# A change to a kernel

A Trainium2 kernel in Tile. Each change is traced through the code before it is run; then its result is given, and at the end why.

## The inputs

From the reference program:

~~~python
D_MODEL = 1024
BATCH = 1
SEQ = 2048
DEPTH = 1
N_MIXERS = 2
N_MEM = 256
MIX_WIDTH = D_MODEL
MEM_HEADS = 4
MEM_WIDTH = MIX_WIDTH // 4
MEM_HEAD_DIM = MEM_WIDTH // MEM_HEADS
MAIN_WIDTH = MIX_WIDTH - MEM_WIDTH
MLA_HEADS = 12
QK_NOPE = 64
QK_ROPE = 32
V_HEAD = MAIN_WIDTH // MLA_HEADS
Q_LORA = (3 * D_MODEL) // 8
KV_LORA = D_MODEL // 4
ROPE_THETA = 10000.0
Q_BLOCK = 128
FNET_GROUPS = 4
FNET_GROUP_DIM = MAIN_WIDTH // FNET_GROUPS
EPS = 1e-6
MLA_IN = Q_LORA + KV_LORA + QK_ROPE + MEM_WIDTH + MIX_WIDTH
FNET_IN = MAIN_WIDTH + MEM_WIDTH + MIX_WIDTH
kernel_name = "hybrid_mla_fnet_memory_encoder"
_drawn_inputs = setup_inputs
def setup_inputs(seed: int = 0) -> dict:
    key = jax.random.key(seed)
    ks = jax.random.split(key, 24)
    f32 = jnp.float32
    def w(k, shape, fan_in):
        return jax.random.normal(k, shape, f32) * (fan_in ** -0.5)
    def gain(k, n):
        return 1.0 + 0.02 * jax.random.normal(k, (n,), f32)
    x = jax.random.normal(ks[0], (BATCH, SEQ, D_MODEL), f32)
    mem = jax.random.normal(ks[1], (BATCH, N_MEM, D_MODEL), f32)
    offsets = jax.random.randint(ks[2], (BATCH, 1), 0, 1024, dtype=jnp.int32)
    positions = (jnp.arange(SEQ, dtype=jnp.int32)[None, :] + offsets).astype(jnp.int32)
    return {
        "x": x,
        "mem": mem,
        "positions": positions,
        "norm_g_l0": gain(ks[3], D_MODEL),
        "w_in_l0": w(ks[4], (D_MODEL, MLA_IN), D_MODEL),
        "q_norm_g_l0": gain(ks[5], Q_LORA),
        "kv_norm_g_l0": gain(ks[6], KV_LORA),
        "w_uq_l0": w(ks[7], (Q_LORA, MLA_HEADS * (QK_NOPE + QK_ROPE)), Q_LORA),
        "w_ukv_l0": w(ks[8], (KV_LORA, MLA_HEADS * (QK_NOPE + V_HEAD)), KV_LORA),
        "mem_norm_g_l0": gain(ks[9], D_MODEL),
        "w_mem_kv_l0": w(ks[10], (D_MODEL, 2 * MEM_WIDTH), D_MODEL),
        "w_out_l0": w(ks[11], (MIX_WIDTH, D_MODEL), MIX_WIDTH),
        "norm_g_l1": gain(ks[12], D_MODEL),
        "w_in_l1": w(ks[13], (D_MODEL, FNET_IN), D_MODEL),
        "w_fnet_l1": w(ks[14], (FNET_GROUPS, FNET_GROUP_DIM, FNET_GROUP_DIM), FNET_GROUP_DIM),
        "mem_norm_g_l1": gain(ks[15], D_MODEL),
        "w_mem_kv_l1": w(ks[16], (D_MODEL, 2 * MEM_WIDTH), D_MODEL),
        "w_out_l1": w(ks[17], (MIX_WIDTH, D_MODEL), MIX_WIDTH),
        "final_norm_g": gain(ks[18], D_MODEL),
    }
def setup_inputs(seed=0):
    import zlib
    import numpy as np
    out = dict(_drawn_inputs(seed))
    spreads = {}
    factors = {'norm_g_l0': 8.0,
     'q_norm_g_l0': 8.0,
     'kv_norm_g_l0': 8.0,
     'mem_norm_g_l0': 8.0,
     'final_norm_g': 2.903}
    for name, (base, spread) in spreads.items():
        noise = np.random.default_rng([zlib.crc32(name.encode()), seed]).standard_normal(out[name].shape)
        drawn = base * np.exp(spread * noise) if base else spread * noise
        out[name] = __import__('jax').numpy.asarray(drawn.astype(out[name].dtype))
    for name, factor in factors.items():
        out[name] = (out[name] * factor).astype(out[name].dtype)
    return out
~~~

## The kernel

This version passes the check below. Parts that the changes do not touch are left out, as marked.

~~~python
from contextlib import ExitStack
import concourse.bass as bass
import concourse.tile as tile
from concourse import mybir
from concourse.masks import make_identity
from concourse._compat import with_exitstack
F16 = mybir.dt.float16
F32 = mybir.dt.float32
BF16 = mybir.dt.bfloat16
I32 = mybir.dt.int32
AF = mybir.ActivationFunctionType
ALU = mybir.AluOpType
AX = mybir.AxisListType
PSUM = bass.MemoryType.PSUM
P = 128
SEQ = 2048
DM = 1024
NT = SEQ // P
NK = DM // P
NMEM = 256
HEADS = 12
NPAIR = HEADS // 2
NOPE = 64
ROPE = 32
QKD = NOPE + ROPE
VD = 64
MHEADS = 4
QL = 384
KVL = 256
NW1 = QL + KVL + ROPE
QMEM = 256
GATE = 1024
EPS = 1e-6
CH = 512
NCH = SEQ // CH
TPC = CH // P
WS = 64.0
IWS = 1.0 / WS
XS = 16.0
XW = 1.0 / (XS * WS)
BS = 1.0 / 16.0
STATS = {7: (9, 10), 8: (11, 12), 9: (13, 14), 10: (15,)}
MEM_POINTS = (1, 3, 6, 10)
PREP_POINTS = (2, 5, 8)
WO_AT = [(40 + (8 + 8 * i) // 16, (8 + 8 * i) % 16, f, i) for i in range(8) for f in (0, 1)]
WO_AT += [(43 + (24 + 6 * i) // 16, (24 + 6 * i) % 16, f, i) for i in range(8) for f in (0, 2)]
LN16 = 2.772588722239781
SC_MLA = 1.0 / float(96.0 ** 0.5)
SC_MEM = 1.0 / 8.0
MROW = 64.0
INV_FREQ = [1.0, 0.5623413324356079, 0.3162277638912201, 0.17782793939113617,
            0.10000000149011612, 0.05623412877321243, 0.03162277862429619, 0.017782794311642647,
            0.009999999776482582, 0.005623413249850273, 0.003162277862429619, 0.0017782794311642647,
            0.0010000000474974513, 0.000562341301701963, 0.0003162277862429619, 0.00017782794020604342]
PI = 3.141592653589793
TWO_PI_PARTS = [6.28125, 0.0019354820251464844, -1.7484555314695172e-07]
MAGIC = 12582912.0
@with_exitstack
def kernel_body(ctx: ExitStack, tc: tile.TileContext, a, out: bass.AP):
    nc = tc.nc
    x = a["x"][0]
    mem = a["mem"][0]
    outf = out[0]
    w_in = a["w_in_l0"]
    sb = ctx.enter_context(tc.tile_pool(name="sb", bufs=1))
    ps = ctx.enter_context(tc.tile_pool(name="ps", bufs=1, space=PSUM))
    TAGS = {"hg": 17, "K": 8, "V": 4, "W1": 8, "x": 4, "cn": 4, "st": 4, "sm": 2,
            "sc": 3, "m": 3, "pv": 2}
    cnt = [0]
    def T(tag, shape, dt):
        cnt[0] += 1
        return sb.tile(shape, dt, tag=tag, bufs=TAGS[tag], name=f"{tag}_{cnt[0]}")
    def PT(tag):
        cnt[0] += 1
        return ps.tile([P, 512], F32, tag=tag, bufs=TAGS[tag], name=f"ps_{tag}_{cnt[0]}")
    strict = [False]
    def mm(o, lhsT, rhs, start, stop):
        ins = nc.tensor.matmul(o, lhsT, rhs, start=start, stop=stop, skip_group_check=True)
        if strict[0]:
            tc.keep_in_program_order(ins)
        return ins
    def transpose(o, i):
        ins = nc.tensor.transpose(o, i, ident)
        if strict[0]:
            tc.keep_in_program_order(ins)
    def stt(o, i0, s, i1, op0, op1):
        nc.vector.scalar_tensor_tensor(out=o, in0=i0, scalar=s, in1=i1, op0=op0, op1=op1)
    def tsc(o, i, s1, s2, op0, op1):
        nc.vector.tensor_scalar(out=o, in0=i, scalar1=s1, scalar2=s2, op0=op0, op1=op1)
    def acopy(o, i, scale=1.0):
        nc.scalar.activation(o, i, AF.Copy, scale=scale)
    def evac_hilo(hi, lo, p, scale=1.0):
        acopy(hi, p, scale)
        if scale == 1.0:
            nc.vector.tensor_tensor(lo, p, hi, op=ALU.subtract)
        else:
            stt(lo, p, scale, hi, ALU.mult, ALU.subtract)
    mhalf = sb.tile([P, 1], F32, name="mhalf")
    nc.gpsimd.memset(mhalf, -0.5)
    warm = T("st", [P, 1], F32)
    nc.scalar.activation(warm, mhalf, AF.Sin)
    ident = sb.tile([P, P], F32, name="ident")
    make_identity(nc, ident)
    ident16 = sb.tile([P, P], F16, name="ident16")
    nc.vector.tensor_copy(ident16, ident)
    ctab = sb.tile([P, NT, 16], F32, name="ctab")
    stab = sb.tile([P, NT, 16], F32, name="stab")
    cqT = sb.tile([P, 2, 3, SEQ], F16, tag="cq", bufs=1, name="cqT")
    ckvT = sb.tile([P, 2, 2, SEQ], F16, tag="ckv", bufs=1, name="ckvT")
    def load(o, i):
        tc.keep_in_program_order(nc.sync.dma_start(o, i))
    def rsqrt(v, r, t):
        nc.gpsimd.tensor_tensor(r, v, mhalf, op=ALU.pow)
        stt(t, v, r, r, ALU.mult, ALU.mult)
        tsc(t, t, -0.5, 1.5, ALU.mult, ALU.add)
        nc.vector.tensor_tensor(r, r, t, op=ALU.mult)
    def rms_rows(src, junk, n, scale=1.0):
        st = T("st", [P, 4], F32)
        nc.scalar.activation(junk, src, AF.Square, scale=scale, accum_out=st[:, 0:1])
        tsc(st[:, 1:2], st[:, 0:1], 1.0 / n, EPS, ALU.mult, ALU.add)
        rsqrt(st[:, 1:2], st[:, 2:3], st[:, 3:4])
        return st[:, 2:3]
    def row_norm(xn):
        hT = T("hg", [P, 2, NK, P], F16)
        r = rms_rows(xn, hT[:, 0].rearrange("p k t -> p (k t)").bitcast(BF16), DM)
        nc.vector.tensor_scalar(out=xn, in0=xn, scalar1=r, scalar2=None, op0=ALU.mult)
        return hT
    def row_T(xn, hT, scale=1.0):
        for hf in range(2):
            pt = PT("m")
            for k in range(4):
                kk = hf * 4 + k
                transpose(pt[:, k * P:(k + 1) * P], xn[:, kk * P:(kk + 1) * P])
            p3 = pt.rearrange("p (k t) -> p k t", k=4)
            evac_hilo(hT[:, 0, hf * 4:hf * 4 + 4, :], hT[:, 1, hf * 4:hf * 4 + 4, :], p3, scale)
    def split_w(hi, lo, src, s=WS):
        acopy(hi, src, s)
        stt(lo, src, s, hi, ALU.mult, ALU.subtract)
    def rope(t1, t2, c, s, pa, pb, pc):
        nc.gpsimd.tensor_tensor(pa, t1, c, op=ALU.mult)
        nc.gpsimd.tensor_tensor(pb, t2, s, op=ALU.mult)
        nc.gpsimd.tensor_tensor(pc, t1, s, op=ALU.mult)
        nc.gpsimd.tensor_tensor(t1, pa, pb, op=ALU.subtract)
        nc.gpsimd.tensor_tensor(pa, t2, c, op=ALU.mult)
        nc.gpsimd.tensor_tensor(t2, pa, pc, op=ALU.add)
    gcol = sb.tile([P, 2 * NK], F32, name="gcol")
    nc.sync.dma_start(gcol, a["gcols"])
    xts = {}
    def load_xT(t):
        xts[t] = T("x", [P, DM], F32)
        load(xts[t], a["xT"][t])
    W1s = []
    def load_w1(k):
        wf = T("hg", [P, NW1], F32)
        nc.sync.dma_start(wf, w_in[k * P:(k + 1) * P, 0:NW1])
        W1s.append(wf)
# ... lines 157 to 168 left out
    rt = sb.tile([P, NT, 2], F32, name="rt")
    def stats(t):
        xs = T("K", [P, DM], F32)
        load(xs, x[t * P:(t + 1) * P, :])
        r = rms_rows(xs, xs, DM)
        for i, c in enumerate((XW, 0.5 * XW)):
            nc.gpsimd.tensor_scalar(out=rt[:, t, i:i + 1], in0=r, scalar1=c, scalar2=None, op0=ALU.mult)
# ... lines 176 to 198 left out
    def w1_hi(k):
        acopy(W1[k][:, 0, :], W1s[k], gcol[:, k:k + 1])
    def w1_lo(k):
        stt(W1[k][:, 1, :], W1s[k], gcol[:, k:k + 1], W1[k][:, 0, :], ALU.mult, ALU.subtract)
    Wg = [None] * NK
    Wm = [T("V", [P, 4, 2, QMEM], F16) for _ in range(2)]
    def load_w2(k):
        wf = T("hg", [P, GATE], F32)
        load(wf, w_in[k * P:(k + 1) * P, NW1 + QMEM:NW1 + QMEM + GATE])
        wt = T("K", [P, 2, GATE], F16)
        split_w(wt[:, 0, :], wt[:, 1, :], wf, gcol[:, k:k + 1])
        Wg[k] = wt
    def load_wm(j):
        wf = T("hg", [P, 4, QMEM], F32)
        load(wf, w_in[j * 512:(j + 1) * 512, NW1:NW1 + QMEM].rearrange("(k p) c -> p k c", p=P))
        for i in range(4):
            split_w(Wm[j][:, i, 0, :], Wm[j][:, i, 1, :], wf[:, i, :], gcol[:, j * 4 + i:j * 4 + i + 1])
    def gemm3(o, hT, wget, fill=None):
        for k in range(NK):
            if fill is not None and k % 2 == 1:
                fill()
            whi, wlo = wget(k)
            mm(o, hT[:, 1, k, :], whi, k == 0, False)
            mm(o, hT[:, 0, k, :], wlo, False, False)
            mm(o, hT[:, 0, k, :], whi, False, k == NK - 1)
# ... lines 224 to 226 left out
    def x_hi(t):
        if t not in xts:
            load_xT(t)
        hTs[t] = T("hg", [P, 2, NK, P], F16)
        ins = nc.scalar.activation(hTs[t][:, 0].rearrange("p k t -> p (k t)"), xts[t], AF.Copy, scale=XS)
        if t > 1:
            tc.keep_in_program_order(ins)
    def x_lo(t):
        h2 = hTs[t].rearrange("p a k t -> p a (k t)")
        stt(h2[:, 1], xts.pop(t), XS, h2[:, 0], ALU.mult, ALU.subtract)
    def split_x(t):
        x_hi(t)
        x_lo(t)
    NB = KVL + ROPE
    def mm1a(pp, hT, k, which, xl, wl, st, sp):
        w = W1[k][:, wl]
        if which == 0:
            mm(pp[0][:, 0:QL], hT[:, xl, k, :], w[:, 0:QL], st, sp)
        else:
            mm(pp[1][:, 0:NB], hT[:, xl, k, :], w[:, QL:NW1], st, sp)
    def gemm1a(pp, hT, which):
        for k in range(NK):
            mm1a(pp, hT, k, which, 1, 0, k == 0, False)
            mm1a(pp, hT, k, which, 0, 1, False, False)
            mm1a(pp, hT, k, which, 0, 0, False, k == NK - 1)
    def start1a():
        pps = {}
        def part(t, k, xl, wl):
            for w in range(2):
                mm1a(pps[t], hTs[t], k, w, xl, wl, k == 0 and xl == wl == 0, k == NK - 1 and wl == 1)
        for k in range(NK):
            w1_hi(k)
            if k < 2:
                x_hi(k)
                pps[k] = (PT("sc"), PT("pv"))
                x_lo(k)
            w1_lo(k)
            if k == 1:
                part(1, 0, 0, 0)
                part(1, 0, 1, 0)
                part(1, 0, 0, 1)
            for xl, wl in ((0, 0), (1, 0), (0, 1)):
                for t in range(min(k + 1, 2)):
                    part(t, k, xl, wl)
        return pps
    def phase1a(t, pp=None):
        if pp is None:
            pp = (PT("sc"), PT("pv"))
# ... lines 275 to 292 left out
        sm = T("sm", [P, 3, 16], F32)
# ... lines 294 to 310 left out
    def load_mem(m):
        xts["m%d" % m] = T("hg", [P, DM], F32)
        load(xts["m%d" % m], mem[m * P:(m + 1) * P, :])
    def load_wmem(j):
# ... lines 315 to 320 left out
        wms.append(wt)
    def wsl(k, hl, lo, n):
        return wms[k // 2][:, hl, k % 2, lo:lo + n]
    def mem_k(i):
# ... lines 325 to 344 left out
        pv = PT("sc")
# ... lines 346 to 348 left out
    gates = [None] * NT
    mems = []
    qmem = {}
    def phase1b(t, fill, after_q):
        hT = hTs[t]
        pQ = PT("sc")
# ... lines 355 to 359 left out
        for n in range(2):
# ... lines 361 to 363 left out
            if n == 0:
                qm = T("W1", [NOPE + 1, MHEADS, 2, P], F16)
                nc.gpsimd.memset(qm[NOPE:NOPE + 1, :, :, :], 0.0)
                pt = PT("m")
                for i in range(2):
                    transpose(pt[:, i * P:(i + 1) * P], qn[:, i * P:(i + 1) * P])
                for j in range(2):
                    evac_hilo(qm[0:NOPE, j::2, 0, :], qm[0:NOPE, j::2, 1, :],
                              pt[j * 64:(j + 1) * 64, 0:2 * P].rearrange("p (i t) -> p i t", i=2))
                qmem[t] = qm
                mems.extend(mem_steps(t))
            g = gt[:, nsl]
            th = T("cn", [P, 512], F32)
            nc.scalar.activation(th, pg, AF.Tanh, scale=rt[:, t, 1:2])
            tsc(g, pg, rt[:, t, 0:1], 0.0, ALU.mult, ALU.min)
            nc.scalar.activation(g, g, AF.Exp)
            nc.scalar.activation(th, th, AF.Abs)
            stt(g, pg, rt[:, t, 1:2], g, ALU.mult, ALU.mult)
            stt(g, th, 1.0, g, ALU.add, ALU.mult)
        gates[t] = gt
    class Group:
        pass
    def max_steps(g):
        steps = []
        nkb = max(1, g.nkeys // 512)
        w = min(512, g.nkeys)
        g.mcol = None
        def part(qt, kb):
            def f():
                if g.mcol is None:
                    g.mcol = T("st", [P, TPC, nkb], F32)
                pm = PT("m")
                mm(pm[:, 0:w], g.qhi[0:g.kd, qt * P:(qt + 1) * P], g.khi(kb * w, w), True, True)
                nc.vector.tensor_reduce(g.mcol[:, qt, kb:kb + 1], pm[:, 0:w], axis=AX.X, op=ALU.max)
            return f
        def fin():
            mr = T("st", [P, TPC], F32)
            if nkb > 1:
                nc.vector.tensor_reduce(mr, g.mcol, axis=AX.X, op=ALU.max)
            else:
                nc.vector.tensor_copy(mr, g.mcol.rearrange("p a b -> p (a b)"))
            mh = T("st", [P, TPC], F16)
            tsc(mh, mr, 1.0 / MROW, -LN16 / (g.scale * MROW), ALU.mult, ALU.add)
            pr = PT("m")
            for qt in range(TPC):
                mm(pr[g.dim:g.dim + 1, qt * P:(qt + 1) * P], mh[:, qt:qt + 1], ident16, qt == 0, qt == TPC - 1)
            acopy(g.qhi[g.dim:g.dim + 1, :], pr[g.dim:g.dim + 1, :])
        for qt in range(TPC):
            for kb in range(nkb):
                steps.append(part(qt, kb))
        steps.append(fin)
        return steps
    ucount = [0]
    def scores(g, u):
        s = PT(g.sctag)
        kl = g.klo(u * P, P)
        kh = g.khi(u * P, P)
        kh1 = g.khi(u * P, P, g.dim + 1 - g.kd)
        mm(s, kl, g.qhi[0:g.kd, :], True, False)
        mm(s, kh, g.qlo[0:g.kd, :], False, False)
        mm(s, kh1, g.qhi[0:g.dim + 1, :], False, True)
        phl, pf = g.alloc()
        if pf is None:
            pf = s
        cast = g.last and u % 2 == 0
        if not cast:
            nc.scalar.activation(phl[:, 0, :], s, AF.Exp, scale=g.scale)
        nc.scalar.activation(pf, s, AF.Exp, scale=g.scale)
        if cast:
            nc.vector.tensor_copy(phl[:, 0, :], pf)
        eng = nc.gpsimd if (g.pool_every and ucount[0] % g.pool_every == 0) else nc.vector
        ucount[0] += 1
        eng.tensor_tensor(phl[:, 1, :], pf, phl[:, 0, :], op=ALU.subtract)
        g.p[u] = phl
    def pv(g, u):
        if u == 0:
            g.pv = [PT(g.pvtag), PT(g.pvtag)]
        phl = g.p.pop(u)
        last = u == g.nkeys // P - 1
        vl, vh = g.v(u)
        W = 2 * VD + 1
        for qt in range(TPC):
            o = g.pv[qt // 2]
            b = (qt % 2) * W
            mm(o[:, b:b + W], phl[:, 0, qt * P:(qt + 1) * P], vl, u == 0 and qt % 2 == 0, False)
            mm(o[:, b + VD:b + W], phl[:, 1, qt * P:(qt + 1) * P], vh, False, last)
    def norm_pair(o3):
        sm = T("sm", [P, 2, VD], F32)
        rc = T("st", [P, 2, 1], F32)
        acopy(sm, o3[:, :, 0:VD])
        nc.vector.reciprocal(rc, o3[:, :, 2 * VD:2 * VD + 1])
        nc.vector.tensor_tensor(sm, o3[:, :, VD:2 * VD], sm, op=ALU.add)
        return [(j, sm[:, j, :], rc[:, j, :]) for j in range(2)]
    def evac(g):
        W = 2 * VD + 1
        for i in range(2):
            o3 = g.pv[i][:, 0:2 * W].rearrange("p (q w) -> p q w", q=2)
            for j, sm, r in norm_pair(o3):
                gs = gates[g.c * TPC + i * 2 + j][:, g.col:g.col + VD]
                stt(gs, sm, r, gs, ALU.mult, ALU.mult)
    LAG = 3
    class Stream:
        def __init__(self):
            self.pending = []
        def unit(self, g, u):
            scores(g, u)
            self.pending.append((g, u))
            if len(self.pending) > LAG:
                self.pop()
        def pop(self):
            g, u = self.pending.pop(0)
            pv(g, u)
            if u == g.nkeys // P - 1:
                evac(g)
        def flush(self):
            while self.pending:
                self.pop()
    stream = Stream()
    mtile = []
    def mem_steps(t):
        q = qmem.pop(t)
        st = {}
        W = 2 * VD + 1
        def kt(h, hl, o, n):
            return kmem[0][0:NOPE + 1, h // 2, h % 2, hl, o:o + n]
        def mx():
            mc = T("st", [P, MHEADS], F32)
            for i in range(2):
                pm = PT("m")
                for j in range(2):
                    h = 2 * i + j
                    mm(pm[:, j * NMEM:(j + 1) * NMEM], q[0:NOPE + 1, h, 0, :], kt(h, 0, 0, NMEM), j == 0, True)
                nc.vector.tensor_reduce(mc[:, 2 * i:2 * i + 2], pm.rearrange("p (j k) -> p j k", j=2),
                                        axis=AX.X, op=ALU.max)
            mh = T("st", [P, MHEADS], F16)
            tsc(mh, mc, 1.0 / MROW, -LN16 / (SC_MEM * MROW), ALU.mult, ALU.add)
            st["mh"] = mh
        def fin():
            pr = PT("m")
            for h in range(MHEADS):
                mm(pr[NOPE:NOPE + 1, h * P:(h + 1) * P], st["mh"][:, h:h + 1], ident16, h == 0, h == MHEADS - 1)
            acopy(q[NOPE:NOPE + 1, :, 0, :], pr[NOPE:NOPE + 1, :].rearrange("p (h t) -> p h t", h=MHEADS))
        def sc():
            if not mtile:
                mtile.append(T("V", [P, 2, 2, CH], F16))
            for u in range(2):
                s = PT("pv" if t < NT - 1 else "m")
                for h in range(MHEADS):
                    o = s[:, h * P:(h + 1) * P]
                    mm(o, kt(h, 1, u * P, P), q[:, h, 0, :], h == 0, False)
                    mm(o, kt(h, 0, u * P, P), q[:, h, 1, :], False, False)
                    mm(o, kt(h, 0, u * P, P), q[:, h, 0, :], False, True)
                ph = mtile[0][:, u]
                nc.scalar.activation(ph[:, 0, :], s, AF.Exp, scale=SC_MEM)
                nc.scalar.activation(s, s, AF.Exp, scale=SC_MEM)
                nc.vector.tensor_tensor(ph[:, 1, :], s, ph[:, 0, :], op=ALU.subtract)
        def pvs():
            for i in range(2):
                o = PT("pv" if t < NT - 1 else "m")
                for j in range(2):
                    h = 2 * i + j
                    b = j * W
                    for u in range(2):
                        ph = mtile[0][:, u]
                        mm(o[:, b:b + W], ph[:, 0, h * P:(h + 1) * P], vmem[0][:, u, h, :], u == 0 and j == 0, False)
                        mm(o[:, b + VD:b + W], ph[:, 1, h * P:(h + 1) * P], vmem[0][:, u, h, VD:W], False, u == 1)
                o3 = o[:, 0:2 * W].rearrange("p (q w) -> p q w", q=2)
                for j, sm, r in norm_pair(o3):
                    col = HEADS * VD + (2 * i + j) * VD
                    gs = gates[t][:, col:col + VD]
                    stt(gs, sm, r, gs, ALU.mult, ALU.mult)
        return [mx, fin, sc, pvs]
    upool = []
    uidx = [0]
    def mla_alloc():
        if not upool:
            upool.extend(T("K", [P, 1024], F32) for _ in range(4))
        tl = upool[uidx[0] % 4]
        uidx[0] += 1
        return tl[:, 0:512].bitcast(F16).rearrange("p (a b) -> p a b", a=2), tl[:, 512:1024]
    Kt = {}
    Vt = {}
    Qt = {}
    Wp = {}
    Ws = {}
    def load_wp(p):
        su = T("cn", [P, 3, 2 * QKD], F32)
        nc.sync.dma_start(su, a["wuq"][p].rearrange("(k p) c -> p k c", p=P))
        sk = T("cn", [P, 2, 2 * P], F32)
        nc.sync.dma_start(sk, a["wukv"][p].rearrange("(k p) c -> p k c", p=P))
        Ws[p] = (su, sk)
    def prep_w(p):
        if p not in Ws:
            load_wp(p)
        su, sk = Ws.pop(p)
        wu = T("W1", [P, 2, 3, 2 * QKD], F16)
        split_w(wu[:, 0], wu[:, 1], su)
        wk = T("W1", [P, 2, 2, 2 * P], F16)
        split_w(wk[:, 0], wk[:, 1], sk)
        Wp[p] = (wu, wk)
    def alloc_k(p):
        ktag = "x" if p % 2 == 0 else "K"
        Kt[p] = [[T(ktag, [P, SEQ], F16) for _ in range(2)] if p or hd else list(krT) for hd in range(2)]
        for hd in range(2):
            hi, lo = Kt[p][hd]
            if hi is not krT[0]:
                nc.sync.dma_start(hi[NOPE:QKD, :], krT[0][NOPE:QKD, :])
                nc.sync.dma_start(lo[NOPE:QKD, :], krT[1][NOPE:QKD, :])
            nc.gpsimd.memset(hi[QKD:QKD + 1, :], -MROW)
        krT[0], krT[1] = Kt[p][0]
    def alloc_v(p):
        Vt[p] = [T("V", [P, NT, 2 * VD + 1], F16) for _ in range(2)]
        for hd in range(2):
            nc.gpsimd.memset(Vt[p][hd][:, :, 2 * VD:2 * VD + 1], 1.0 / BS)
    def prep_k(p, c):
        wk = Wp[p][1]
        pk = PT("m")
        sl = slice(c * CH, (c + 1) * CH)
        for k in range(2):
            whi = wk[:, 0, k, 0:P]
            wlo = wk[:, 1, k, 0:P]
            mm(pk, wlo, ckvT[:, 0, k, sl], k == 0, False)
            mm(pk, whi, ckvT[:, 1, k, sl], False, False)
            mm(pk, whi, ckvT[:, 0, k, sl], False, k == 1)
        for hd in range(2):
            hi, lo = Kt[p][hd]
            evac_hilo(hi[0:NOPE, sl], lo[0:NOPE, sl], pk[hd * 64:(hd + 1) * 64, :], IWS)
    def prep_v(p, c):
        wk = Wp[p][1]
        pk = PT("m")
        for i in range(4):
            t = c * 4 + i
            ts_ = slice(t * P, (t + 1) * P)
            for k in range(2):
                vhi = wk[:, 0, k, P:2 * P]
                vlo = wk[:, 1, k, P:2 * P]
                o = pk[:, i * P:(i + 1) * P]
                mm(o, ckvT[:, 1, k, ts_], vhi, k == 0 and i == 0, False)
                mm(o, ckvT[:, 0, k, ts_], vlo, False, False)
                mm(o, ckvT[:, 0, k, ts_], vhi, False, k == 1)
        p4 = pk.rearrange("p (i h d) -> p i h d", i=4, h=2)
        for hd in range(2):
            v = Vt[p][hd]
            evac_hilo(v[:, c * 4:c * 4 + 4, VD:2 * VD], v[:, c * 4:c * 4 + 4, 0:VD], p4[:, :, hd, :], IWS)
    def prep_q_steps(p, c):
        hold = {}
        sl = slice(c * CH, (c + 1) * CH)
        NP = 2 * NOPE
        RP = 2 * ROPE
        def rope_nat():
            wu = Wp[p][0]
            pq = PT("m")
            for i in range(TPC):
                ts_ = slice((c * TPC + i) * P, (c * TPC + i + 1) * P)
                o = pq[:, i * RP:(i + 1) * RP]
                for k in range(3):
                    mm(o, cqT[:, 1, k, ts_], wu[:, 0, k, NP:], k == 0 and i == 0, False)
                    mm(o, cqT[:, 0, k, ts_], wu[:, 1, k, NP:], False, False)
                    mm(o, cqT[:, 0, k, ts_], wu[:, 0, k, NP:], False, k == 2)
            W = TPC * RP
            qn = T("cn", [P, W + 3 * P], F32)
            acopy(qn[:, 0:W], pq[:, 0:W], IWS)
            q4 = qn[:, 0:W].rearrange("p (t h d) -> p t h d", t=TPC, h=2)
            pa, pb, pc = [qn[:, W + n * P:W + (n + 1) * P].rearrange("p (t h f) -> p t h f", t=TPC, h=2)
                          for n in range(3)]
            t0 = c * TPC
            cs = ctab[:, t0:t0 + TPC, :].unsqueeze(2).to_broadcast([P, TPC, 2, 16])
            sn = stab[:, t0:t0 + TPC, :].unsqueeze(2).to_broadcast([P, TPC, 2, 16])
            rope(q4[:, :, :, 0:16], q4[:, :, :, 16:32], cs, sn, pa, pb, pc)
            hold["q"] = qn
        def nope():
            wu = Wp[p][0]
            pq = PT("m")
            for k in range(3):
                mm(pq, wu[:, 1, k, 0:NP], cqT[:, 0, k, sl], k == 0, False)
                mm(pq, wu[:, 0, k, 0:NP], cqT[:, 1, k, sl], False, False)
                mm(pq, wu[:, 0, k, 0:NP], cqT[:, 0, k, sl], False, k == 2)
            for hd in range(2):
                qt = T("W1", [QKD + 1, 2, CH], F16)
                evac_hilo(qt[0:NOPE, 0, :], qt[0:NOPE, 1, :], pq[hd * NOPE:(hd + 1) * NOPE, :], IWS)
                Qt[(p, hd, c)] = qt
        def tr():
            pq = PT("m")
            for i in range(TPC):
                transpose(pq[0:RP, i * P:(i + 1) * P], hold["q"][:, i * RP:(i + 1) * RP])
            for hd in range(2):
                qt = Qt[(p, hd, c)]
                evac_hilo(qt[NOPE:QKD, 0, :], qt[NOPE:QKD, 1, :], pq[hd * ROPE:(hd + 1) * ROPE, :])
        return [rope_nat, nope, tr]
    def mla_group(p, hd, c):
        g = Group()
        g.kd = QKD
        g.c, g.col = c, (p * 2 + hd) * VD
        g.nkeys, g.dim, g.scale = SEQ, QKD, SC_MLA
        hi, lo = Kt[p][hd]
        g.khi = lambda o, n, e=0: hi[0:QKD + e, o:o + n]
        g.klo = lambda o, n: lo[0:QKD, o:o + n]
        qt = Qt[(p, hd, c)]
        g.qhi, g.qlo = qt[:, 0, :], qt[:, 1, :]
        g.v = lambda u: (Vt[p][hd][:, u, :], Vt[p][hd][:, u, VD:2 * VD + 1])
        g.p = {}
        g.pool_every = 1 if (p, hd, c) == (0, 0, 0) else 3
        g.last = (p, hd, c) == (NPAIR - 1, 1, NCH - 1)
        g.pvtag, g.sctag = "pv", "sc"
        g.alloc = mla_alloc
        return g
    krT[:] = [T("x", [P, SEQ], F16), T("x", [P, SEQ], F16)]
    mnorm = {}
    pps = start1a()
    split_x(2)
    make_tables()
    stats(0)
    stats(1)
    for t in range(NT):
        i = t + 3 if t < 3 else t + 1
        if i not in hTs and i < NT:
            split_x(i)
        phase1a(t, pps.get(t))
        for i in STATS.get(t, (t + 2,) if t < 7 else ()):
            stats(i)
        if t in (1, 2):
# ... lines 685 to 687 left out
        if t in (3, 4):
            hTs["m%d" % (t - 3)] = mnorm[t - 3]
            row_T(xts.pop("m%d" % (t - 3)), mnorm[t - 3])
        if 2 <= t <= 5:
            load_wmem(t - 2)
# ... lines 693 to 703 left out
    point = [0]
    def fill():
        i = point[0] % 12
        point[0] += 1
        if mems and i in MEM_POINTS:
            mems.pop(0)()
        elif todo and i in PREP_POINTS:
            todo.pop(0)()
    first = {}
    def first_max():
        first["g"] = mla_group(0, 0, 0)
        todo.extend(max_steps(first["g"]))
    strict[0] = True
    for t in range(NT):
        after_q = lambda: None
        if t == NT - 1:
            after_q = lambda: (alloc_v(0), todo.extend([lambda c=c: prep_v(0, c) for c in range(NCH)]))
        phase1b(t, fill, after_q)
        if t == 0:
            post1a(NT - 1)
            alloc_k(0)
            prep_w(0)
            todo.extend([lambda c=c: prep_k(0, c) for c in range(NCH)] + prep_q_steps(0, 0))
            todo.append(first_max)
    for s in todo:
        s()
    strict[0] = False
    order = [(p, hd, c) for p in range(NPAIR) for c in range(NCH) for hd in range(2)]
    cur = first["g"]
    wot = []
    wob = {}
    wo_in = a["w_out_l0"]
    raw = {}
    def load_wo(i):
        j, n = i // 2, i % 2
        r = []
        for b in range(2):
            t = T("cn", [P, 2, 256], F32)
            rows = wo_in[(j + 4 * b) * P:(j + 4 * b + 1) * P, :].rearrange("p (b c) -> p b c", b=2)
            nc.sync.dma_start(t, rows[:, :, n * 256:(n + 1) * 256])
            r.append(t)
        raw[i] = r
    def wo_hilo(hi, lo, src, eng):
        if eng is nc.scalar:
            tc.keep_in_program_order(nc.scalar.activation(hi, src, AF.Copy, scale=WS))
            acopy(src, src, WS)
            nc.gpsimd.tensor_tensor(lo, src, hi, op=ALU.subtract)
            return
        else:
            tc.keep_in_program_order(eng.tensor_scalar(out=hi, in0=src, scalar1=WS, scalar2=None, op0=ALU.mult))
        stt(lo, src, WS, hi, ALU.mult, ALU.subtract)
    def wo_diff(i):
        j, n = i // 2, i % 2
        r1, r2 = raw.pop(i)
        if not wot:
            wot.extend(T("x", [P, 2, 2, 512], F16) for _ in range(4))
            wob["t"] = sb.tile([P, 4, 2, 2, 512], F16, tag="ckv", bufs=1, name="wob_t")
        sub = lambda o, x0, x1: nc.gpsimd.tensor_tensor(o, x0, x1, op=ALU.subtract)
        tc.keep_in_program_order(sub(r1[:, 0], r1[:, 1], r1[:, 0]))
        sub(r1[:, 1], r2[:, 1], r1[:, 1])
        sub(r2[:, 1], r2[:, 1], r1[:, 0])
        sub(r2[:, 0], r2[:, 0], r2[:, 1])
        nsl = slice(n * 256, (n + 1) * 256)
        wo_hilo(wot[j][:, 0, :, nsl], wot[j][:, 1, :, nsl], r1, nc.gpsimd)
        wo_hilo(wob["t"][:, j, 0, :, nsl], wob["t"][:, j, 1, :, nsl], r2, nc.scalar)
    def wo_base(i):
        j, n = i // 2, i % 2
        r1, r2 = raw.pop(i)
        if "b" not in wob:
            wob["b"] = sb.tile([P, 4, 2, 3, 512], F16, tag="cq", bufs=1, name="wob_b")
        w = wob["b"]
        nsl = slice(n * 256, (n + 1) * 256)
        wo_hilo(w[:, j, 0, 0, nsl], w[:, j, 1, 0, nsl], r1[:, 0], nc.gpsimd)
        wo_hilo(w[:, j, 0, 1:3, nsl], w[:, j, 1, 1:3, nsl], r2, nc.gpsimd)
    def wo(name, k, hl):
        if name in ("T1", "T3"):
            return wot[k][:, hl, ("T1", "T3").index(name), :]
        if name in ("T4", "T2"):
            return wob["t"][:, k, hl, ("T4", "T2").index(name), :]
        return wob["b"][:, k, hl, ("B11", "B21", "B22").index(name), :]
    for gi, (p, hd, c) in enumerate(order):
        fill = [[] for _ in range(16)]
        j = gi % 8
        if hd == 0:
            np_, nc_ = (p, c + 1) if c < NCH - 1 else (p + 1, 0)
            if p == NPAIR - 1 and c:
                np_, nc_ = p, c + 2
        if hd == 0 or gi == len(order) - 7:
            if hd:
                np_, nc_ = p, 2
            if np_ < NPAIR and nc_ < NCH:
                st = prep_q_steps(np_, nc_)
                for u, s in zip((3, 6, 11), st):
                    fill[u].append(s)
        if gi == 0:
            for n, s in enumerate(mems):
                fill[3 * n].append(s)
        if p + 1 < NPAIR:
            if j == 0:
                fill[8].append(lambda p=p: prep_w(p + 1))
                fill[12].append(lambda p=p: (alloc_k(p + 1), alloc_v(p + 1)))
            if j in (1, 3):
                for n, u in ((0, 3), (1, 11)):
                    fill[u].append(lambda p=p, cc=(j // 2) * 2 + n: prep_k(p + 1, cc))
            if j in (5, 7):
                for n, u in ((0, 3), (1, 11)):
                    fill[u].append(lambda p=p, cc=((j - 4) // 2) * 2 + n: prep_v(p + 1, cc))
        for g, u, f, i in WO_AT:
            if g == gi:
                fill[u].append(lambda f=f, i=i: (load_wo, wo_diff, wo_base)[f](i))
        if gi + 1 < len(order):
            hold = {}
            def mk(n, key):
                def f():
                    if "g" not in hold:
                        hold["g"] = mla_group(*key)
                        hold["s"] = max_steps(hold["g"])
                    hold["s"][n]()
                return f
            for n in range(16):
                fill[(n * 13) // 16 if True else n].append(mk(n, order[gi + 1]))
            fill[14].append(mk(16, order[gi + 1]))
        for u in range(16):
            stream.unit(cur, u)
            for s in fill[u]:
                s()
        if gi + 1 < len(order):
            cur = hold["g"]
    stream.flush()
    gf = T("V", [P, DM], F32)
    nc.scalar.dma_start(gf, a["final_norm_g"].partition_broadcast(P))
    SC = IWS / BS
    ops = {}
    def branch_T(i):
        o = {}
        g1, g2 = gates[2 * i], gates[2 * i + 1]
        def tr(src, h):
            pt = PT("m")
            for k in range(4):
                transpose(pt[:, k * P:(k + 1) * P], src[:, (h * 4 + k) * P:(h * 4 + k + 1) * P])
            return pt
        def hilo(name, p, dst, eng):
            hi, lo = dst[:, 0:4 * P], dst[:, 4 * P:8 * P]
            acopy(hi, p)
            eng.tensor_tensor(lo, p, hi, op=ALU.subtract)
            o[name] = dst
        def comb(x0, x1, op, out=None):
            t = out if out is not None else T("cn", [P, 512], F32)
            nc.vector.tensor_tensor(t, x0, x1, op=op)
            return t
        half = T("hg", [P, 2, 8 * P], F16)
        a11 = tr(g1, 0)
        hilo("A11", a11, half[:, 0], nc.vector)
        a21 = tr(g2, 0)
        a22 = tr(g2, 1)
        s3 = T("cn", [P, 512], F32)
        acopy(s3, a21)
        s1 = comb(s3, a22, ALU.add)
        s2 = comb(s1, a11, ALU.subtract)
        hilo("S2", s2, T("W1", [P, 8 * P], F16), nc.gpsimd)
# ... lines 864 to 868 left out
        def rest():
            a12 = tr(g1, 1)
            hilo("A12", a12, half[:, 1], nc.vector)
            s4 = comb(a12, s2, ALU.subtract)
            hilo("S4", s4, T("W1", [P, 8 * P], F16), nc.gpsimd)
        return rest
    chain = [None]
    def prod(*args):
        if chain[0] is None or args[1]:
            chain[0] = prod_mm(*args)
        else:
            with tc.issue_after(chain[0].ins):
                chain[0] = prod_mm(*args)
    def prod_mm(ps_, i, an, wn, start, stop, cols=slice(0, 512)):
        at = ops[i][an]
        o = ps_[:, cols]
# ... lines 885 to 892 left out
    L, R = slice(0, 512), slice(512, DM)
    def finish(t, y, junk):
        r = rms_rows(y, junk, DM)
        stt(y, y, r, gf, ALU.mult, ALU.mult)
        nc.sync.dma_start(outf[t * P:(t + 1) * P, :], y)
    branch_T(0)()
    for i in range(NT // 2):
        strict[0] = i > 0
        t0, t1 = 2 * i, 2 * i + 1
        last = i == NT // 2 - 1
# ... lines 903 to 907 left out
        X, Y, Z = PT("pv" if i else "sc"), PT("sc"), PT("sc")
# ... lines 909 to 937 left out
    def square(y, junk, cs, n):
        nc.scalar.activation(junk[:, cs], y[:, cs], AF.Square, accum_out=sq[:, n:n + 1])
    def rstd(n0, n1):
        st = T("st", [P, 4], F32)
        nc.vector.tensor_reduce(st[:, 0:1], sq[:, n0:n1], axis=AX.X, op=ALU.add)
        tsc(st[:, 1:2], st[:, 0:1], 1.0 / DM, EPS, ALU.mult, ALU.add)
        rsqrt(st[:, 1:2], st[:, 2:3], st[:, 3:4])
        return st[:, 2:3]
# ... lines 946 to 953 left out
    for n in range(2):
        cs = slice(n * 256, (n + 1) * 256)
        ys = slice(512 + n * 256, 512 + (n + 1) * 256)
        Z = PT("pv" if n else "sc")
# ... lines 958 to 966 left out
_INS = ["x", "mem", "w_in_l0", "q_norm_g_l0", "kv_norm_g_l0", "w_mem_kv_l0", "w_out_l0", "final_norm_g"]
def kernel(**inputs):
# ... lines 969 to 974 left out
    def put(name, a):
        a = _np.ascontiguousarray(a)
        arrays[f"in_{name}_dram"] = a
        aps[name] = nc.dram_tensor(f"in_{name}_dram", a.shape, mybir.dt.from_np(a.dtype),
                                   kind="ExternalInput").ap()
# ... lines 980 to 992 left out
    out = nc.dram_tensor("out_0_dram", (1, SEQ, DM), F32, kind="ExternalOutput").ap()
# ... lines 994 to 998 left out
~~~

## The check

Each version is built for the chip and then run in the instruction-level simulator with its race detector on. The run must end, and the outputs must be finite and agree with the reference within bounds. A version can fail by a data race, a semaphore race, a deadlock, NaN or inf, wrong values, a read of memory that it has not written, or a refusal by the build. The simulator fills memory that was never written with NaN and refuses most reads of bytes that still belong to an earlier tile. Tile gives a tile its slot at its first write; tiles of one tag take their slots in the order in which the code first writes them, while other ready work may be reordered; a deadlock over slots is found when the kernel is built. The race detector takes semaphore waits and drains, with what follows from them, as order. Queue order serves between TensorE's matmuls and transposes, except in the row-tile case below; on another engine it does not order a compute instruction's write after an earlier compute instruction's read, whatever the distance. It also counts as data races, when nothing orders them, two engines on one PSUM bank and 32-partition quadrant, reads included; two matmuls from different row tiles of one tiling mode into one bank and quadrant; and two Pool instructions in which different Q7 cores both read or both write the same 16 partitions, the cores being counted from each operand's start partition. A wait on an engine's compute instruction covers its earlier compute instructions. Most reads of SBUF or PSUM bytes last written under another tensor's name are refused, padding included.

## Change 1, to the kernel above

~~~diff
--- before.py
+++ after.py
@@ -44,6 +44,8 @@
 PREP_POINTS = (2, 5, 8)
 WO_AT = [(40 + (8 + 8 * i) // 16, (8 + 8 * i) % 16, f, i) for i in range(8) for f in (0, 1)]
 WO_AT += [(43 + (24 + 6 * i) // 16, (24 + 6 * i) % 16, f, i) for i in range(8) for f in (0, 2)]
+MIXED = [(p, c) for p in range(6) for c in range(4) if c % 2 and (p, c) != (5, 3)]
+POOL_LO = lambda n, mix: n % 3 == 0
 LN16 = 2.772588722239781
 SC_MLA = 1.0 / float(96.0 ** 0.5)
 SC_MEM = 1.0 / 8.0
@@ -65,13 +67,18 @@
     sb = ctx.enter_context(tc.tile_pool(name="sb", bufs=1))
     ps = ctx.enter_context(tc.tile_pool(name="ps", bufs=1, space=PSUM))
     TAGS = {"hg": 17, "K": 8, "V": 4, "W1": 8, "x": 4, "cn": 4, "st": 4, "sm": 2,
-            "sc": 3, "m": 3, "pv": 2}
+            "a": 2, "b": 3, "m": 1, "pv": 2}
     cnt = [0]
     def T(tag, shape, dt):
         cnt[0] += 1
         return sb.tile(shape, dt, tag=tag, bufs=TAGS[tag], name=f"{tag}_{cnt[0]}")
+    mixed = [False]
     def PT(tag):
         cnt[0] += 1
+        if tag == "sc":
+            tag = "b"
+        elif tag == "m" and not mixed[0] and cnt[0] % 3:
+            tag = "a"
         return ps.tile([P, 512], F32, tag=tag, bufs=TAGS[tag], name=f"ps_{tag}_{cnt[0]}")
     strict = [False]
     def mm(o, lhsT, rhs, start, stop):
@@ -413,62 +420,88 @@
                 steps.append(part(qt, kb))
         steps.append(fin)
         return steps
+    pieces = []
     ucount = [0]
+    def take():
+        if not pieces:
+            for tag in ["K"] * 4 + ["hg"]:
+                t = T(tag, [P, 2, 1024], F16)
+                pieces.extend(t[:, i] for i in range(2))
+        return pieces.pop(0)
+    def minus(lo, pf, hi):
+        eng = nc.gpsimd if POOL_LO(ucount[0], mixed[0]) else nc.vector
+        ucount[0] += 1
+        eng.tensor_tensor(lo, pf, hi, op=ALU.subtract)
     def scores(g, u):
-        s = PT(g.sctag)
+        s = PT("a" if mixed[0] else "b")
         kl = g.klo(u * P, P)
         kh = g.khi(u * P, P)
         kh1 = g.khi(u * P, P, g.dim + 1 - g.kd)
         mm(s, kl, g.qhi[0:g.kd, :], True, False)
         mm(s, kh, g.qlo[0:g.kd, :], False, False)
         mm(s, kh1, g.qhi[0:g.dim + 1, :], False, True)
-        phl, pf = g.alloc()
-        if pf is None:
-            pf = s
-        cast = g.last and u % 2 == 0
-        if not cast:
-            nc.scalar.activation(phl[:, 0, :], s, AF.Exp, scale=g.scale)
-        nc.scalar.activation(pf, s, AF.Exp, scale=g.scale)
-        if cast:
-            nc.vector.tensor_copy(phl[:, 0, :], pf)
-        eng = nc.gpsimd if (g.pool_every and ucount[0] % g.pool_every == 0) else nc.vector
-        ucount[0] += 1
-        eng.tensor_tensor(phl[:, 1, :], pf, phl[:, 0, :], op=ALU.subtract)
-        g.p[u] = phl
+        ph, pf = take(), take()
+        g.p[u] = ph
+        phl, pff = ph.rearrange("p (a b) -> p a b", a=2), pf.bitcast(F32)
+        nc.scalar.activation(phl[:, 0, :], s, AF.Exp, scale=g.scale)
+        nc.scalar.activation(pff, s, AF.Exp, scale=g.scale)
+        minus(phl[:, 1, :], pff, phl[:, 0, :])
+        pieces.append(pf)
     def pv(g, u):
         if u == 0:
-            g.pv = [PT(g.pvtag), PT(g.pvtag)]
-        phl = g.p.pop(u)
+            g.pv = [PT("pv")] if g.one else [PT("pv"), PT("pv")]
+        ph = g.p.pop(u)
+        phl = ph.rearrange("p (a b) -> p a b", a=2)
         last = u == g.nkeys // P - 1
         vl, vh = g.v(u)
         W = 2 * VD + 1
         for qt in range(TPC):
-            o = g.pv[qt // 2]
-            b = (qt % 2) * W
-            mm(o[:, b:b + W], phl[:, 0, qt * P:(qt + 1) * P], vl, u == 0 and qt % 2 == 0, False)
-            mm(o[:, b + VD:b + W], phl[:, 1, qt * P:(qt + 1) * P], vh, False, last)
+            o = g.pv[0 if g.one else qt // 2]
+            b = (qt if g.one else qt % 2) * W
+            first = u == 0 and (qt == 0 or not g.one and qt == 2)
+            hi, lo = phl[:, 0, qt * P:(qt + 1) * P], phl[:, 1, qt * P:(qt + 1) * P]
+            if g.one and qt == TPC - 1:
+                mm(o[:, b:b + VD + 1], hi, vh, False, False)
+                mm(o[:, b:b + VD], hi, vl[:, 0:VD], False, False)
+                mm(o[:, b:b + VD + 1], lo, vh, False, last)
+            else:
+                mm(o[:, b:b + W], hi, vl, first, False)
+                mm(o[:, b + VD:b + W], lo, vh, False, last)
+        pieces.append(ph)
     def norm_pair(o3):
-        sm = T("sm", [P, 2, VD], F32)
-        rc = T("st", [P, 2, 1], F32)
+        nq = o3.shape[1]
+        sm = T("sm", [P, nq, VD], F32)
+        rc = T("st", [P, nq, 1], F32)
         acopy(sm, o3[:, :, 0:VD])
         nc.vector.reciprocal(rc, o3[:, :, 2 * VD:2 * VD + 1])
         nc.vector.tensor_tensor(sm, o3[:, :, VD:2 * VD], sm, op=ALU.add)
-        return [(j, sm[:, j, :], rc[:, j, :]) for j in range(2)]
+        return [(j, sm[:, j, :], rc[:, j, :]) for j in range(nq)]
     def evac(g):
         W = 2 * VD + 1
+        def gate(qt, sm, r):
+            gs = gates[g.c * TPC + qt][:, g.col:g.col + VD]
+            stt(gs, sm, r, gs, ALU.mult, ALU.mult)
+        if g.one:
+            o = g.pv[0]
+            for j, sm, r in norm_pair(o[:, 0:2 * W].rearrange("p (q w) -> p q w", q=2)):
+                gate(j, sm, r)
+            for j, sm, r in norm_pair(o[:, 2 * W:3 * W].rearrange("p (q w) -> p q w", q=1)):
+                gate(2, sm, r)
+            rc = T("st", [P, 1], F32)
+            nc.vector.reciprocal(rc, o[:, 3 * W + VD:3 * W + VD + 1])
+            gate(3, o[:, 3 * W:3 * W + VD], rc)
+            return
         for i in range(2):
-            o3 = g.pv[i][:, 0:2 * W].rearrange("p (q w) -> p q w", q=2)
-            for j, sm, r in norm_pair(o3):
-                gs = gates[g.c * TPC + i * 2 + j][:, g.col:g.col + VD]
-                stt(gs, sm, r, gs, ALU.mult, ALU.mult)
-    LAG = 3
+            for j, sm, r in norm_pair(g.pv[i][:, 0:2 * W].rearrange("p (q w) -> p q w", q=2)):
+                gate(2 * i + j, sm, r)
+    LAG, LAG_MIXED = 3, 2
     class Stream:
         def __init__(self):
             self.pending = []
         def unit(self, g, u):
             scores(g, u)
             self.pending.append((g, u))
-            if len(self.pending) > LAG:
+            while len(self.pending) > (LAG_MIXED if mixed[0] else LAG):
                 self.pop()
         def pop(self):
             g, u = self.pending.pop(0)
@@ -533,14 +566,6 @@
                     gs = gates[t][:, col:col + VD]
                     stt(gs, sm, r, gs, ALU.mult, ALU.mult)
         return [mx, fin, sc, pvs]
-    upool = []
-    uidx = [0]
-    def mla_alloc():
-        if not upool:
-            upool.extend(T("K", [P, 1024], F32) for _ in range(4))
-        tl = upool[uidx[0] % 4]
-        uidx[0] += 1
-        return tl[:, 0:512].bitcast(F16).rearrange("p (a b) -> p a b", a=2), tl[:, 512:1024]
     Kt = {}
     Vt = {}
     Qt = {}
@@ -662,11 +687,87 @@
         g.qhi, g.qlo = qt[:, 0, :], qt[:, 1, :]
         g.v = lambda u: (Vt[p][hd][:, u, :], Vt[p][hd][:, u, VD:2 * VD + 1])
         g.p = {}
-        g.pool_every = 1 if (p, hd, c) == (0, 0, 0) else 3
-        g.last = (p, hd, c) == (NPAIR - 1, 1, NCH - 1)
-        g.pvtag, g.sctag = "pv", "sc"
-        g.alloc = mla_alloc
+        g.one = (p, c) in MIXED
         return g
+    bun = []
+    bn = [0]
+    S, row, acc, bp, bt = {}, {}, {}, {}, {}
+    def b_scores(n):
+        p, c, qt, kb = bun[n]
+        hi, lo = Kt[p][1]
+        q = Qt[(p, 1, c)]
+        qs = slice(qt * P, (qt + 1) * P)
+        ks = slice(kb * CH, (kb + 1) * CH)
+        s = PT("b")
+        mm(s, q[0:QKD, 1, qs], hi[0:QKD, ks], True, False)
+        mm(s, q[0:QKD, 0, qs], lo[0:QKD, ks], False, False)
+        mm(s, q[0:QKD, 0, qs], hi[0:QKD, ks], False, True)
+        S[n] = s
+        if kb == 0:
+            row[n] = T("st", [P, 8], F32)
+        r = row[n - kb]
+        nc.vector.tensor_reduce(r[:, kb:kb + 1], s, axis=AX.X, op=ALU.max)
+        if kb % 2:
+            h = kb // 2
+            nc.vector.tensor_reduce(r[:, 4 + h:5 + h], r[:, 0:kb + 1], axis=AX.X, op=ALU.max)
+            tsc(r[:, 6 + h:7 + h], r[:, 4 + h:5 + h], -SC_MLA, LN16, ALU.mult, ALU.add)
+    def b_exps(n):
+        kb = bun[n][3]
+        b = row[n - kb][:, 6 + kb // 2:7 + kb // 2]
+        s = S.pop(n)
+        ph, pf = take(), take()
+        bp[n] = ph
+        phl, pff = ph.rearrange("p (a b) -> p a b", a=2), pf.bitcast(F32)
+        nc.scalar.activation(phl[:, 0], s, AF.Exp, bias=b, scale=SC_MLA)
+        nc.scalar.activation(pff, s, AF.Exp, bias=b, scale=SC_MLA)
+        minus(phl[:, 1], pff, phl[:, 0])
+        pieces.append(pf)
+    def b_turn(n):
+        ph = bp.pop(n)
+        bt[n] = take()
+        nc.sync.dma_start(bt[n].rearrange("p (j q) -> p j q", q=P), ph, transpose=True)
+        pieces.append(ph)
+    def b_pv(n):
+        p, c, qt, kb = bun[n]
+        W = 2 * VD + 1
+        if kb == 0:
+            acc[n] = PT("pv")
+        o = acc[n - kb]
+        tl = bt.pop(n)
+        pt = tl.rearrange("p (j q) -> p j q", q=P)
+        b = (kb // 2) * W
+        for j in range(4):
+            v = Vt[p][1][:, kb * 4 + j, :]
+            mm(o[:, b:b + W], pt[:, j, :], v, kb == 0 and j == 0, False)
+            mm(o[:, b + VD:b + W], pt[:, 4 + j, :], v[:, VD:W], False, kb % 2 == 1 and j == 3)
+        pieces.append(tl)
+        if kb < NCH - 1:
+            return
+        del acc[n - kb]
+        r = row.pop(n - kb)
+        w = T("st", [P, 2], F32)
+        nc.scalar.activation(w[:, 0:1], r[:, 6:7], AF.Exp, bias=r[:, 7:8], scale=-1.0)
+        tp = take()
+        t = tp.bitcast(F32)[:, 0:W]
+        acopy(t, o[:, 0:W], w[:, 0:1])
+        nc.vector.tensor_tensor(t, o[:, W:2 * W], t, op=ALU.add)
+        nc.vector.reciprocal(w[:, 1:2], t[:, 2 * VD:W])
+        nc.gpsimd.tensor_tensor(t[:, 0:VD], t[:, 0:VD], t[:, VD:2 * VD], op=ALU.add)
+        col = (p * 2 + 1) * VD
+        gs = gates[c * TPC + qt][:, col:col + VD]
+        stt(gs, t[:, 0:VD], w[:, 1:2], gs, ALU.mult, ALU.mult)
+        pieces.append(tp)
+    E_LAG, T_LAG, PV_LAG = 2, 3, 5
+    def b_step():
+        n = bn[0]
+        if n == len(bun):
+            if not any(bun[-PV_LAG:]):
+                return
+            bun.append(None)
+        bn[0] += 1
+        for lag, f in ((0, b_scores), (PV_LAG, b_pv), (E_LAG, b_exps), (T_LAG, b_turn)):
+            if n >= lag and bun[n - lag]:
+                f(n - lag)
     krT[:] = [T("x", [P, SEQ], F16), T("x", [P, SEQ], F16)]
     mnorm = {}
     pps = start1a()
@@ -728,7 +829,6 @@
     for s in todo:
         s()
     strict[0] = False
-    order = [(p, hd, c) for p in range(NPAIR) for c in range(NCH) for hd in range(2)]
     cur = first["g"]
     wot = []
     wob = {}
@@ -781,55 +881,65 @@
         if name in ("T4", "T2"):
             return wob["t"][:, k, hl, ("T4", "T2").index(name), :]
         return wob["b"][:, k, hl, ("B11", "B21", "B22").index(name), :]
-    for gi, (p, hd, c) in enumerate(order):
-        fill = [[] for _ in range(16)]
-        j = gi % 8
-        if hd == 0:
-            np_, nc_ = (p, c + 1) if c < NCH - 1 else (p + 1, 0)
-            if p == NPAIR - 1 and c:
-                np_, nc_ = p, c + 2
-        if hd == 0 or gi == len(order) - 7:
-            if hd:
-                np_, nc_ = p, 2
-            if np_ < NPAIR and nc_ < NCH:
-                st = prep_q_steps(np_, nc_)
-                for u, s in zip((3, 6, 11), st):
-                    fill[u].append(s)
-        if gi == 0:
+    chunks = [(p, c) for p in range(NPAIR) for c in range(NCH)]
+    order = [(p, hd, c) for p, c in chunks for hd in range(1 if (p, c) in MIXED else 2)]
+    og = [0]
+    for ci, (p, c) in enumerate(chunks):
+        mix = (p, c) in MIXED
+        fill = [[] for _ in range(32)]
+        np_, nc_ = (p, c + 1) if c < NCH - 1 else (p + 1, 0)
+        preps = [(0, np_, nc_)]
+        if p == NPAIR - 1:
+            preps = [(0, p, 1), (16, p, 2)] if c == 0 else [(0, p, 3)] if c == 1 else []
+        for u0, pp, cc in preps:
+            if pp < NPAIR:
+                for u, s in zip((1, 4, 7) if mix else (3, 6, 11), prep_q_steps(pp, cc)):
+                    fill[u0 + u].append(s)
+        if ci == 0:
             for n, s in enumerate(mems):
                 fill[3 * n].append(s)
         if p + 1 < NPAIR:
-            if j == 0:
+            if c == 0:
                 fill[8].append(lambda p=p: prep_w(p + 1))
                 fill[12].append(lambda p=p: (alloc_k(p + 1), alloc_v(p + 1)))
-            if j in (1, 3):
-                for n, u in ((0, 3), (1, 11)):
-                    fill[u].append(lambda p=p, cc=(j // 2) * 2 + n: prep_k(p + 1, cc))
-            if j in (5, 7):
-                for n, u in ((0, 3), (1, 11)):
-                    fill[u].append(lambda p=p, cc=((j - 4) // 2) * 2 + n: prep_v(p + 1, cc))
+            for n, u in ((0, 10 if mix else 19), (1, 13 if mix else 27)):
+                if c < 2:
+                    fill[u].append(lambda p=p, cc=c * 2 + n: prep_k(p + 1, cc))
+                else:
+                    fill[u].append(lambda p=p, cc=(c - 2) * 2 + n: prep_v(p + 1, cc))
         for g, u, f, i in WO_AT:
-            if g == gi:
-                fill[u].append(lambda f=f, i=i: (load_wo, wo_diff, wo_base)[f](i))
-        if gi + 1 < len(order):
+            if g // 2 == ci:
+                fill[(g % 2) * 16 + u].append(lambda f=f, i=i: (load_wo, wo_diff, wo_base)[f](i))
+        if mix:
+            bun.extend((p, c, qt, kb) for qt in range(TPC) for kb in range(NCH))
+        mixed[0] = mix
+        for h in range(1 if mix else 2):
+            og[0] += 1
             hold = {}
-            def mk(n, key):
-                def f():
-                    if "g" not in hold:
-                        hold["g"] = mla_group(*key)
-                        hold["s"] = max_steps(hold["g"])
-                    hold["s"][n]()
-                return f
-            for n in range(16):
-                fill[(n * 13) // 16 if True else n].append(mk(n, order[gi + 1]))
-            fill[14].append(mk(16, order[gi + 1]))
-        for u in range(16):
-            stream.unit(cur, u)
-            for s in fill[u]:
-                s()
-        if gi + 1 < len(order):
-            cur = hold["g"]
+            def max_step(n, hold=hold, key=order[og[0]] if og[0] < len(order) else None):
+                if not hold:
+                    hold["g"] = mla_group(*key)
+                    hold["s"] = max_steps(hold["g"])
+                hold["s"][n]()
+            span = 32 if mix else 16
+            at = [[] for _ in range(span)]
+            if og[0] < len(order):
+                for n in range(17):
+                    at[(14 + n if n < 16 else 31) if mix else (n * 13 // 16 if n < 16 else 14)].append(lambda n=n, f=max_step: f(n))
+            for u in range(span):
+                if mix and u % 2:
+                    b_step()
+                else:
+                    stream.unit(cur, u // 2 if mix else u)
+                    if not mix:
+                        b_step()
+                for s in fill[h * 16 + u] + at[u]:
+                    s()
+            if og[0] < len(order):
+                cur = hold["g"]
     stream.flush()
+    for _ in range(PV_LAG):
+        b_step()
     gf = T("V", [P, DM], F32)
     nc.scalar.dma_start(gf, a["final_norm_g"].partition_broadcast(P))
     SC = IWS / BS
~~~

### Trace

1. The hunks in order.
- Constants: `MIXED` (odd c, without (5, 3): 11 chunks) and `POOL_LO`.
- PSUM tags become "a": 2, "b": 3, "m": 1, "pv": 2. `PT` maps "sc" to "b", and "m" to "a" when unmixed and `cnt[0] % 3` is nonzero.
- `take`, `minus`, `scores`, `pv`, `norm_pair`, `evac`, `Stream`: ten [P, 1024] F16 pieces cut from four "K" tiles and one "hg" tile; one "pv" bank for `g.one`; lag 2 when mixed.
- `mla_alloc` and `upool` are removed.
- `g.one` and the bundle path are added: `b_scores` ("b", "st" tile `row`), `b_exps`, `b_turn` (DMA transpose), `b_pv` ("pv", "st" tile `w`), `b_step`.
- The old `order` is removed. The main loop runs over chunks, with five trailing `b_step` calls.

2. PSUM total: 2 + 3 + 1 + 2 = 8 banks, as before. In `branch_T`, `a11`, `a21` and `a22` may all land in "a". `acopy(s3, a21)` frees `a21` without needing `a22`, so a third "a" tile can get a slot on the printed lines. Lines 864 to 868, 903 to 907 and 909 to 937 are left out, as are parts of phase1a and phase1b.

3. Is "hg" full? `gates` and `half` explain 17 if the 16 gate tiles use "hg"; that line is left out. The pieces tile stays read until `stream.flush()`, and `half` is written after it, so 16 + 1 fits the printed code.

4. Does `take` ever refill? An empty list would allocate four more "K" tiles while four hold pieces and four serve Kt of odd p. In a mixed chunk the stream holds 2 `ph` between steps. At a b step, `b_pv(n-5)` returns `bt[n-5]`, leaving `bt[n-4]` and `bp[n-3]`. `b_exps` takes 2, which makes 2 + 2 + 2 = 6 held; `b_turn` brings it back to 6. At a stream step, 2 stream pieces, `bp` 1 and `bt` 2 plus 2 taken make 7. In the unmixed drain the figure is 3 + 3 + 2 = 8. Ten pieces are never exhausted.

5. Bundle timing. In chunk (0,0), `bun` is empty, `any([])` is false and `b_step` returns. Chunk (0,1) adds n = 0..15, run at u = 2n + 1. Chunk (0,2) appends None five times (n = 16..20), finishing `b_exps(14..15)`, `b_turn(13..15)` and `b_pv(11..15)`. The last mixed chunk is (5,1), drained in (5,2).

6. "b" with 3 slots. Step n writes S[n], then `b_exps(n-2)` releases S[n-2]. S[n] takes the slot of S[n-3], released at step n-1. The bias for kb 0 is written at kb 1, one step before its exps. At (0,2) u = 0, `scores` runs with `mixed[0]` false and takes "b" before `b_step`. S[14] and S[15] are live, S[13] was read at step 15, so the third slot is free. At u = 1 the slot of the finished stream score or of S[14] serves.

7. "pv" with 2 slots. Group (0,1,0) has two tiles; its pending u = 13, 14, 15 pop at mixed u = 0 (two) and u = 2, then `evac`. Group (0,0,1) writes its single tile at u = 4. `acc[0]` is written at n = 5, u = 11; `acc[4]` at n = 9 follows the finish of `acc[0]` at n = 8. In (0,2) the lag is 3: old units 14 and 15 pop at u = 1 and 2, new unit 0 pops at u = 3. Its first tile takes the freed group slot. `acc[12]` is first written at n = 17 (u = 1), after `acc[8]` finished at n = 16, and finishes at n = 20 (u = 4). But `pv` of unit 0 at u = 3 writes both tiles: qt 0 and 1 into the first, qt 2 and 3 into the second. The second needs a slot while the first tile and `acc[12]` are live. `acc[12]` still needs `b_pv(14)` (u = 3, after the unit) and `b_pv(15)`. Those matmuls need only `bt[14]`, `bt[15]` and Vt, and `strict[0]` is false. The scheduler may run them first unless piece reuse ties them back.

8. That tie, by hand. `b_turn(15)` runs at n = 18 (u = 2), so `bt[15]` is written before the blocked `pv`. The tail of `b_pv(15)` takes `tp`, a piece from the front of the list. The blocked unit's `ph` was appended at u = 3. With ten pieces and about six held, the list holds about four. After that append, `b_pv(14)` appends one, u = 4 `scores` takes two, and `pv` of unit 1 appends. `tp` is the third take after the append. Counting before u = 3: stream 3 (new 0, 1, 2), `bt[14]`, `bt[15]`, so 5 held and 5 free. `scores(3)` takes two and returns `pf`, leaving 4 ahead of `ph(0)`. u = 4 takes two, and `tp` is the third of those four, not `ph(0)`. No cycle through pieces.

9. "st" with 4 slots, live tiles in mixed chunk (0,1). `row[4q]` is written at n = 4q and last read at n = 4q + 8, where `b_scores` first writes `row[4q+8]`. So at n = 8 (u = 17) `row[0]`, `row[4]` and `row[8]` are live. `max_step(0)` runs at `at[14]` and writes `g.mcol`, an "st" tile read until `fin` at u = 31. That makes four. `b_pv(3)` then asks for `w = T("st", [P, 2], F32)`, a fifth.

10. Can any of the four go first? `row[0]` is last read by `nc.scalar.activation(w[:, 0:1], r[:, 6:7], AF.Exp, bias=r[:, 7:8], ...)`, the very write of `w`. `row[4]` needs its own later `w`. `row[8]` precedes `w` in write order and lives longer. `mcol` is last read by `tensor_reduce(mr, g.mcol, ...)`, which writes `mr`, a later "st" tile, written after `w`. Without `mcol` the three rows plus `w` would just fit; with it no slot can be released. Tiles of one tag are first written in code order (`row[0]` u = 1, `row[4]` u = 9, `mcol` u = 14, `row[8]` u = 17, `w` u = 17), so no reordering helps. This is a slot deadlock on every schedule, found at build.

11. Remaining places. `b_turn` issues from `nc.sync`, F16, SBUF destination, 128 partitions: the Trainium skill, "DMA: Bandwidth & Descriptors", asks for HWDGE, a 2-byte dtype and an SBUF target, all met. Whether the builder accepts a [128, 8, 128] output from a [128, 1024] input, the Trainium skill does not say; a refusal there would come while tracing. In `g.one`, qt 3 ends at 387 + 65 = 452 of 512 columns, and one `first` flag at qt 0 clears the bank before the disjoint columns are written. `b_pv` uses columns 0..257 with one start. `minus` on GpSimd has only SBUF operands. The weight `exp(b1 - b0)` rescales the first half correctly.

12. Weighing. The "st" shortage at u = 17 of chunk (0,1) follows from printed lines and holds on every schedule. A refusal of the transpose shape is only possible. The build is expected to report a deadlock over slots.

Verdict before the run: it deadlocks (chance of passing: 5 in 100).

### Result

The version deadlocked.

~~~text
DeadlockException: Deadlock detected!
Tile x_1066_8736 (needed by I-8742, InstMemset from kernel.py::597) is waiting for a slot of tag 'x' of pool 'sb' (bufs=4); all of that tag's slots are held by x_24_116, x_25_117, x_290_2290, x_291_2291.
Tile K_1416_11772 (needed by I-11778, InstMemset from kernel.py::597) is waiting for a slot of tag 'K' of pool 'sb' (bufs=8); all of that tag's slots are held by K_662_5330, K_663_5331, K_664_5332, K_665_5333, K_716_5700, K_717_5701, K_718_5702, K_719_5703.
Tile V_1070_8746 (needed by I-8748, InstMemset from kernel.py::602) is waiting for a slot of tag 'V' of pool 'sb' (bufs=4); all of that tag's slots are held by V_637_5087, V_638_5088, V_720_5710, V_721_5711.
Tile ps_pv_817_6528 (needed by I-6529, InstMatmult from kernel.py::85) is waiting for a slot of tag 'pv' of pool 'ps' (bufs=2); all of that tag's slots are held by ps_pv_785_6226, ps_pv_799_6356.
Tile ps_b_821_6563 (needed by I-6564, InstMatmult from kernel.py::85) is waiting for a slot of tag 'b' of pool 'ps' (bufs=3); all of that tag's slots are held by ps_b_806_6433, ps_b_810_6474, ps_b_816_6521.
Tile st_812_6488 (needed by I-6489, InstActivation from kernel.py::749) is waiting for a slot of tag 'st' of pool 'sb' (bufs=4); all of that tag's slots are held by st_775_6136, st_795_6316, st_804_6429, st_811_6478.
Tile ps_a_842_6752 (needed by I-6753, InstMatmult from kernel.py::85) is waiting for a slot of tag 'a' of pool 'ps' (bufs=2); all of that tag's slots are held by ps_a_833_6671, ps_a_838_6713.
If the tiles on a line above must be live at the same time, raise bufs= for their tag or give some of them another tag.
  line 1104, in kernel: with _tile.TileContext(nc, schedule_with_timeline_sim=True) as tc:
~~~

## Why change 1 failed

Another version passed the same check. Against the failing version:

~~~diff
--- before.py
+++ after.py
@@ -398,7 +398,7 @@
         def part(qt, kb):
             def f():
                 if g.mcol is None:
-                    g.mcol = T("st", [P, TPC, nkb], F32)
+                    g.mcol = gcol.rearrange("p (a b) -> p a b", a=TPC)
                 pm = PT("m")
                 mm(pm[:, 0:w], g.qhi[0:g.kd, qt * P:(qt + 1) * P], g.khi(kb * w, w), True, True)
                 nc.vector.tensor_reduce(g.mcol[:, qt, kb:kb + 1], pm[:, 0:w], axis=AX.X, op=ALU.max)
@@ -704,7 +704,7 @@
         mm(s, q[0:QKD, 0, qs], hi[0:QKD, ks], False, True)
         S[n] = s
         if kb == 0:
-            row[n] = T("st", [P, 8], F32)
+            row[n] = rt.rearrange("p a b -> p (a b)")[:, (n // 4 % 4) * 8:(n // 4 % 4 + 1) * 8]
         r = row[n - kb]
         nc.vector.tensor_reduce(r[:, kb:kb + 1], s, axis=AX.X, op=ALU.max)
         if kb % 2:
~~~

The message names tile `st_812_6488`, needed by the activation I-6489, waiting on tag "st" (bufs=4). This is likely `w` in `b_pv`; the four holders are likely `row[0]`, `row[4]`, `g.mcol` and `row[8]`. In chunk (0,1) they are first written at u = 1, 9, 14 and 17, and at u = 17 `b_pv(3)` asks for `w = T("st", [P, 2], F32)`.

The check states the deciding rule: a tile gets its slot at its first write, in code order within a tag. `row[0]` is last read by `activation(w[:, 0:1], r[:, 6:7], ...)`, the write that is waiting. The other rows and `mcol` are last read by writes of later "st" tiles. The other waits listed likely queue behind this one.

`g.mcol` was an "st" tile in the original kernel too, where no `row` tiles competed with it.

The repair places `mcol` in `gcol` (4 × 4 = 16 columns) and the rows in four 8-column slices of `rt` (32 columns). This removes the long-lived tiles from "st", which cures the shortage; either hunk alone is not run.

On a chip. The build stops while the instructions are being ordered, so no program exists and nothing reaches a chip.

The trace in hindsight. Steps 9 and 10 decided it. Step 4's "the figure is 3 + 3 + 2 = 8" holds. At (0,2) u = 0, `b_exps(14)` runs with three stream pieces, `bp[13]`, `bt[12]` and two taken, making 7. At u = 1, `scores` runs with 3 + `bp[14]`, `bt[12]`, `bt[13]` + 2 = 8, but `b_exps(15)` reaches only 3 + 2 + 2 = 7, so the peak is 8. One detail of step 2 is false: `a11`, `a21` and `a22` cannot all land in "a". Their three `PT("m")` calls take consecutive values of `cnt[0]`, so exactly one value is a multiple of 3 and that tile stays in "m". The verdict does not rest on it.

Steps 2 and 3 rested on left-out lines. The passing version keeps `b_turn`, so the builder accepts the transpose shape; the "pv" doubt of steps 7 and 8 also closes, for the build and simulator only.

To carry over. When a change adds long-lived tiles to a small shared tag such as "st", count the live tiles at each new allocation, including those of interleaved fill steps. Check in particular whether a tile's last reader is itself the first write of another tile of that tag.
